# A change to a kernel

A Trainium2 kernel in raw Bass. Each change is traced through the code before it is run; then its result is given, and at the end why.

## The inputs

From the reference program:

~~~python
D_MODEL = 1024
BATCH = 1
SEQ = 256
DEPTH = 1
GRID_W = 64
CTX_LEN = 256
EPS = 1e-6
DN_HEADS = 4
DN_DK = 128
DN_DV = 128
DN_KEY = DN_HEADS * DN_DK
DN_VAL = DN_HEADS * DN_DV
DN_CONV = 3
CHUNK = 64
SC_WIDTH = 512
SC_CONV = 3
FN_GROUPS = 4
FN_GROUP_DIM = 128
FN_WIDTH = FN_GROUPS * FN_GROUP_DIM
N_BRANCH = 3
D_FF = ((8 * D_MODEL // 3 + 255) // 256) * 256
IN_SIZES = (2 * DN_KEY + DN_VAL, DN_VAL, 4 * DN_HEADS, 3 * SC_WIDTH, FN_WIDTH)
N_IN = 2 * DN_KEY + DN_VAL + DN_VAL + 4 * DN_HEADS + 3 * SC_WIDTH + FN_WIDTH
DEPTH_2 = 2
HEAD_DIM = 64
ROPE_BASE = 10000.0
CHUNK_2 = 128
D_RET = D_MODEL // 2
D_MLSTM = D_MODEL // 2
H_RET = D_RET // HEAD_DIM
H_MLSTM = D_MLSTM // HEAD_DIM
CONV_W = 3
AB_IN = 4 * D_RET + 4 * D_MLSTM + 4 * H_MLSTM
AB_SPLITS = tuple(int(s) for s in np.cumsum([D_RET] * 4 + [D_MLSTM] * 4))
H_ATTN = D_MODEL // HEAD_DIM
H_KV = 4
GQA_G = H_ATTN // H_KV
WINDOW = 128
BLK = 128
ATTN_IN = D_MODEL + 2 * H_KV * HEAD_DIM
def setup_inputs(seed=0):
    out = dict(first_inputs(seed))
    for name, value in second_inputs(seed + 1).items():
        if name != "x":
            out[name + "_2"] = value
    return out
def setup_inputs(seed=0):
    import zlib
    import numpy as np
    out = dict(_drawn_inputs(seed))
    spreads = {}
    factors = {'ctx': 12.032,
     'c_ctx': 20.693,
     'norm1_g': 6.198,
     'dn_a_log': 2.978,
     'dn_onorm_g': 35.307,
     'b_gate': 8.0,
     'norm2_g': 8.0,
     'final_g': 2.683,
     'norm_w_2': 5.555,
     'ret_norm_w_2': 8.0,
     'mlstm_conv_b_2': 64.0,
     'mlstm_norm_w_2': 46.26,
     'attn_q_norm_w_2': 21.458,
     'attn_k_norm_w_2': 8.0,
     'attn_sink_2': 8.0}
    for name, (base, spread) in spreads.items():
        noise = np.random.default_rng([zlib.crc32(name.encode()), seed]).standard_normal(out[name].shape)
        drawn = base * np.exp(spread * noise) if base else spread * noise
        out[name] = jnp.asarray(drawn.astype(out[name].dtype))
    for name, factor in factors.items():
        out[name] = (out[name] * factor).astype(out[name].dtype)
    return out
~~~

## The kernel

This version passes the check below. Parts that the changes do not touch are left out, as marked.

~~~python
import numpy as np
import concourse.bass as bass
import concourse.mybir as mybir
F32 = mybir.dt.float32
F32R = mybir.dt.float32r
ALU = mybir.AluOpType
ACT = mybir.ActivationFunctionType
AX = mybir.AxisListType
P = 128
D = 1024
KD = D // P
L = 256
T = 2 * L
CH = 128
NC = T // CH
GRID = 64
FF = ((8 * D // 3 + 255) // 256) * 256
KF = FF // P
BANKS = 8
RAW = 3
# ... lines 21 to 27 stand in the diff
LV = 7
MOD_LEVELS = (1, 3, 5)
SMALL = {}
_n = 0
for _name, _w in (("cvec", 32), ("bmod", 144), ("gain", 48), ("fing", 8), ("bgate", 24), ("dconv", 36),
# ... lines 33 to 42 left out
        n += w
    return at, n
CALL, NCALL = _columns((("ident", P), ("mean_d", P), ("ones", P), ("mean_128", P), ("mean_64", P), ("big_f", P),
                        ("big_b", P)))
# ... lines 47 to 54 stand in the diff
ALL_POOL = ("z", "scc", "sx", "sb", "fn", "mg", "mv", "mo")
def make_plan():
    tile, chunks, entries, entry_of, fences = {}, [], [], {}, []
    def add(*key):
        tile[key] = len(tile)
    def chunk(name, i):
        chunks.append({"name": name, "i": i, "last": None, "entries": []})
    def direct(keys):
        for key in keys:
            add(*key)
        chunks[-1]["last"] = len(tile) - 1
    def entry(words, keys):
        c = chunks[-1]
        off = sum(entries[e]["words"] for e in c["entries"])
# ... lines 69 to 72 left out
        nth = sum(e["by"] == by for e in entries) + 1
        entries.append({"chunk": len(chunks) - 1, "off": off, "words": words, "by": by, "nth": nth})
    def split(name, i, keys, words=KD * P):
        chunk(name, i)
# ... lines 77 to 80 left out
    def load(name, i, keys):
        chunk(name, i)
# ... lines 83 to 88 left out
    def by_token(name, i, keys):
        chunk(name, i)
# ... lines 91 to 97 left out
    mods = [0]
    def mod(count=1):
        for _ in range(count):
            n = mods[0]
            if n < MODS:
                chunk("mod", n)
                direct([("modrow", n)])
# ... lines 105 to 110 stand in the diff
        add("sp", name)
    def ffn(name, early=None):
        for g, (k0, nk) in enumerate(GROUPS):
            if g == 2 and early:
                norm(early)
            for j in range(k0, k0 + nk):
# ... lines 117 to 119 left out
                    spread({"0": "a2", "1": "b2", "2": "c2"}[name])
                    mod(1 if name == "0" else 2)
                    use([("fa" + name, 0), ("fb" + name, 0)])
                else:
# ... lines 124 to 132 stand in the diff
        if mods[0] == MODS_FIRST - 1:
            spread("a1")
    for j in range(6):
        split("w_in", j, [("qkv", 2 * j), ("qkv", 2 * j + 1)])
# ... lines 137 to 139 left out
        what, i = (("z", 0), ("scc", 0), ("sx", 0), ("sb", 0), ("fn", 0))[(j - 6) // 2][0], 2 * (j % 2)
# ... lines 141 to 155 left out
    for b, (gate, y) in enumerate((("g1", "ysc"), ("g2", "yfn"))):
# ... lines 157 to 160 left out
        for j in range(2):
            chunk("w_scfn", 2 * b + j)
            direct([(y, 4 * j + i) for i in range(4)])
    fence()
    for s in range(NC + 1):
        two, past = (2 * s, 2 * s + 1), (2 * s - 2, 2 * s - 1)
        if s < NC:
            for n in two:
# ... lines 169 to 177 stand in the diff
                add("V", n)
            for n in past:
                if s > 2:
# ... lines 181 to 218 left out
    for j in range(2):
        chunk("w_dn_out", j)
# ... lines 221 to 234 left out
        what, i = ("rq", "rk")[j // 2], 2 * (j % 2)
# ... lines 236 to 260 left out
        what, i = ("mq", "mk")[j // 2], 2 * (j % 2)
# ... lines 262 to 362 left out
def build(nc, dram, out):
    tile, chunks, entries, entry_of, fences = make_plan()
# ... lines 365 to 367 left out
    def sb(name, shape, at=None, dt=F32):
        n = int(np.prod(shape[1:]))
        start = words[0] if at is None else at
        assert start + n <= limit, (name, start + n, limit)
        if at is None:
            words[0] += n
        return nc.alloc_sbuf_tensor_at(name, list(shape), dt, offset=base + 4 * start)
    raw = [sb(f"raw{i}", [P, SLOT]) for i in range(RAW)]
# ... lines 376 to 385 left out
    mods = sb("mods", [P, 3, 48, 2])
    coef = sb("coef", [P, 6, KD, 2])
# ... lines 388 to 401 left out
    arena = words[0]
    def S(name):
        a, b = SMALL[name]
        return small[:, a:b]
# ... lines 406 to 440 left out
    Tmc = sb("d_Tmc", [P, 2, 4, 64], a2 + 1024 * DB.index("Tm"))
    TTc = sb("d_TTc", [P, 2, 4, 64], a2 + 1024 * DB.index("Tm") + 512)
    Yc = sb("d_Yc", [P, 2, 4, 64], a2 + 1024 * DB.index("Y"))
# ... lines 444 to 449 stand in the diff
    zsave = sb("zsave", [P, 4, L], h_at - 4096)
    RM = sb("RM", [P, T], h_at - 4096 + 1024)
    GT = sb("GT", [P, NC, P], h_at - 4096 + 1536)
# ... lines 453 to 526 left out
    landed = [nc.alloc_semaphore(f"landed{i}") for i in range(RAW)]
# ... lines 528 to 533 left out
    def sem(name):
        if name not in named:
            named[name] = nc.alloc_semaphore(name)
        return named[name]
    def full(eng, *key):
        eng.wait_ge(psum_full, tile[key] + 1)
    def evacuated(eng, *key):
        eng.wait_ge(bank_free[tile[key] % BANKS], tile[key] // BANKS + 1)
    def bank(*key):
        return ps[:, tile[key] % BANKS, :]
    def free(ins, *key):
# ... lines 545 to 550 stand in the diff
        x = entries[e]
        return raw[x["chunk"] % RAW][:, x["off"]:x["off"] + x["words"]]
    def splitter(one):
        done = [0]
# ... lines 555 to 562 left out
    def linker(eng, who, s):
        def link(ins):
            own[who] += 1
            ins.then_inc(s, 1)
            eng.wait_ge(s, own[who])
# ... lines 568 to 572 left out
    def softplus_act(act, link, name, r, midway=None):
# ... lines 574 to 581 left out
        V = nc.vector
# ... lines 583 to 592 left out
    def scan_dve(dve, src, dst, op, start, done):
        V = nc.vector
        for d in range(2):
            rr = slice(32 * d, 32 * d + 32)
            turn = 1 if d == 0 else -1
            for c in range(NC):
                tk = slice(CH * c, CH * c + CH)
                ins = V.tensor_tensor_scan(dst[rr, tk][:, ::turn], CA("ones")[rr, :], src[rr, tk][:, ::turn], start,
# ... lines 601 to 603 left out
    HALF = (slice(0, 64), slice(64, P))
    def groups_of(name):
        return {"a2": (2, 3), "b1c": (0, 1), "c2": (2, 3)}.get(name, (0, 1, 2, 3))
    def group_rows(name):
        gs = groups_of(name)
        return slice(32 * gs[0], 32 * gs[-1] + 32)
# ... lines 610 to 618 left out
    def _(sp):
        sp.dma_start(small[:, 0:NSMALL], dram["small"]).then_inc(sem("small_in"), 16)
        sp.dma_start(call[:], dram["const_all"]).then_inc(sem("small_in"), 16)
        sp.dma_start(res_c[:], dram["ctx"]).then_inc(sem("x_in"), 16)
        sp.dma_start(res_l[:], dram["x"]).then_inc(sem("x_in"), 16)
        for n, ch in enumerate(chunks):
            if n >= RAW:
# ... lines 626 to 633 stand in the diff
                sp.dma_start(c1[:], dram["const_1"]).then_inc(sem("c1_in"), 16)
            if (ch["name"], ch["i"]) == ("ffn_in0", 0):
                full(sp, "ydn", KD - 1)
                sp.dma_start(res_c[:], dram["ctx_2"]).then_inc(sem("ctx2_in"), 16)
                sp.dma_start(c2[:], dram["const_2"]).then_inc(sem("ctx2_in"), 16)
            if (ch["name"], ch["i"]) == ("w_at", 0):
                full(sp, "fo1", 3 * KD - 1)
                sp.dma_start(window[:], dram["window"]).then_inc(sem("window_in"), 16)
        evacuated(sp, "fo2", 3 * KD - 1)
        sp.dma_start(out, res_l[:]).then_inc(sem("stored"), 16)
        sp.wait_ge(sem("stored"), 16)
    @block.gpsimd
    def _(pool):
        link = linker(pool, "pool", pool_own)
# ... lines 648 to 657 left out
        for s in range(NC):
            for lv in range(1, LV - 1):
                for d in range(2):
# ... lines 661 to 669 left out
                    nc.gpsimd.tensor_tensor(Xc[:, d, lv % 2], Ac[:, d],
                                            mask.unsqueeze(1).to_broadcast([P, 4, 64]),
# ... lines 672 to 683 left out
        for s in range(NC):
            if s < 3:
                if s > 0:
                    full(pool, "RU", s - 1)
                for d, c in enumerate(chunk_of(s)):
                    kdec = tin2[:, 8 * d:8 * d + 8].unsqueeze(2).to_broadcast([P, 8, 64])
# ... lines 690 to 729 left out
    def _(pe):
# ... lines 731 to 750 left out
        def dense(key, xh, xl, nk, cols, before=None):
# ... lines 752 to 810 left out
        def mod(count=1):
            for _ in range(count):
                mod_one()
# ... lines 814 to 842 left out
        def latent_spread(key, src):
            b, rn = begin(*key), slice(64, P)
            for g in (2, 3):
                ins = nc.tensor.matmul(b[:, P * g:P * g + P], ident[rn, 32 * g:32 * g + 1].to_broadcast([64, P]),
                                       src[rn, :], start=True, stop=True)
            close(ins)
        def group_spread(key, src, heads=1):
            b = begin(*key)
            for g in range(4):
                rows = (slice(0, P),) if heads == 1 else HALF
                for e, h in enumerate(rows):
                    r = 32 * g + 16 * e
                    ins = nc.tensor.matmul(b[h, P * g:P * g + P], ident[:, r:r + 1].to_broadcast([P, h.stop - h.start]),
# ... lines 856 to 871 left out
        def dense_pair(keys, xh, xl, out_cols, name):
# ... lines 873 to 876 left out
            for k in range(KD):
                pe.wait_ge(sem(name + "_h"), k + 1)
                w = slice(P * k, P * k + P)
# ... lines 880 to 888 left out
        def ffn(nm, norm_name, halves, early=None, after=None):
            cols = slice(T - L * halves, T)
            xh, xl = lambda k: h_hi[:, k, cols], lambda k: h_lo[:, k, cols]
            for g, (k0, nk) in enumerate(GROUPS):
                if g == 2 and early:
                    norm(early)
                for j in range(k0, k0 + nk):
                    if j == 0:
                        mod()
                        spread(norm_name)
                        mod(1 if nm == "0" else 2)
                        dense_pair([("fa" + nm, 0), ("fb" + nm, 0)], xh, xl, cols, norm_name)
                    else:
                        for what in ("fa", "fb"):
# ... lines 903 to 909 stand in the diff
                    if g == 2 and after:
                        behind(after, m)
        pe.wait_ge(sem("small_in"), 32)
        norm("a1")
# ... lines 914 to 925 left out
        for what in ("z", "scc", "sx", "sb", "fn"):
# ... lines 927 to 981 left out
        def before_blocks(s):
            cs = chunk_of(s)
            for d in range(2):
                n, tk = 2 * s + d, slice(CH * cs[d], CH * cs[d] + CH)
# ... lines 986 to 988 left out
                for i in hh:
                    r = 32 * d + i
                    ins = nc.tensor.matmul(b[:, P * i:P * i + P], ident[:, r:r + 1].to_broadcast([P, P]), RM[:, tk],
                                           start=True, stop=True)
                close(ins)
            for d in range(2):
                n, tk = 2 * s + d, slice(CH * cs[d], CH * cs[d] + CH)
# ... lines 996 to 1039 left out
                                           start=True, stop=True)
                close(ins)
        for s in range(NC):
            two = (2 * s, 2 * s + 1)
# ... lines 1044 to 1052 stand in the diff
                b = begin("X0T", n)
                for i in hh:
                    for hf, h in enumerate(HALF):
# ... lines 1056 to 1060 left out
            for lv in range(1, LV - 1):
# ... lines 1062 to 1093 left out
                for n in two:
                    if lat and lv == 1:
                        tk = slice(CH * cs[n % 2], CH * cs[n % 2] + CH)
# ... lines 1097 to 1107 left out
                    ins = nc.tensor.matmul(b[near, 64 * i:64 * i + 64], B["A"][far, d, i, near],
                                           B["TT"][far, d, i, far], start=True, stop=True)
# ... lines 1110 to 1152 left out
        for what, i in (("rq", 2), ("rq", 3), ("rk", 0), ("rk", 1), ("rk", 2), ("rk", 3)):
            hdense((what, i), ALL)
        for what, src, x in (("rswq", "rq", lq), ("rswk", "rk", lk)):
# ... lines 1156 to 1414 left out
    def _(act):
        link = linker(act, "act", act_own)
        A = nc.scalar.activation
# ... lines 1418 to 1427 left out
        def mod(count=1):
            for _ in range(count):
                n = modn[0]
                modn[0] += 1
                if n < MODS:
                    full(act, "modrow", n)
                    free(A(modrow[:, n % 2, :], bank("modrow", n)[:, 0:256], ACT.Copy), "modrow", n)
        def square(name, k, nm_res, dst=sqh):
            for r, cc in nm_res:
                ins = A(dst[:, k, cc], r[:, k, :], ACT.Square)
# ... lines 1438 to 1446 left out
        def behind(name, m, of, nm_res, dst=sqh):
            for k in ((m - 2,) if m < KD - 1 else (m - 2, m - 1, m)):
                if k >= 0:
                    evacuated(act, *of(k))
                    square(name, k, nm_res, dst)
        def shift(name, nidx, nm_res):
            lay, sec = nidx // 2, 3 * (nidx % 2)
            for k in range(KD):
                act.wait_ge(sem(name + "_mul"), k + 1)
                for r, cc in nm_res:
                    v = 0 if r is res_l else 1
                    ins = A(h_hi[:, k, cc], hraw[:, k % 4, cc], ACT.Identity,
                            bias=mods[:, lay, 8 * sec + k, v:v + 1])
                ins.then_inc(sem(name + "_hi"), 1)
        def decay(d, n):
            if d + n == 0:
                act.wait_ge(sem("ctx2_in"), 32)
            if n < 8:
                A((Wd if d == 0 else Wb)[:, 4 * (n % 2) + n // 2, :], K2("dist_f" if d == 0 else "dist_b"), ACT.Exp,
                  scale=S("lgb")[:, 8 * d + n:8 * d + n + 1])
            else:
                A(QD[:, d, n - 8, :], K2("pos_f" if d == 0 else "pos_b"), ACT.Exp,
                  scale=S("lgp")[:, 2 * (n - 8) + d:2 * (n - 8) + d + 1])
        CT, LT = (res_c, slice(0, L)), (res_l, slice(L, T))
        def final_squares(k):
            A(sqh[:, k, L:T], res_l[:, k, :], ACT.Square)
            A(sqh[:, k, 0:L], res_l[:, k, :], ACT.Square, scale=S("fing")[:, k:k + 1]).then_inc(sem("b1_sq"), 1)
        def ffn(nm, halves, early=None, after=None):
            c0 = T - L * halves
            for g, (k0, nk) in enumerate(GROUPS):
# ... lines 1477 to 1480 left out
                for j in range(k0, k0 + nk + 1):
                    if g == 2 and early and j == k0 + 1:
                        full(act, "sp", early)
                        free(A(rstdc[:], bank("sp", early)[:, 0:L], ACT.Copy), "sp", early)
                    if j < k0 + nk:
                        ahead("fa" + nm, j)
                        full(act, "fa" + nm, j)
                        if j >= 4:
# ... lines 1489 to 1495 stand in the diff
                        A(gh[:, i - k0, c0:T], sil[:, i % 4, c0:T], ACT.Copy).then_inc(sem("g_hi" + nm), 1)
                for m in range(KD):
                    ahead("fo" + nm, KD * g + m, depth=min(SPLIT, KD * (3 - g) + 2 - m))
                    if nm == "0" and g < 2 and m < 6:
                        decay(g, 2 * m)
                        decay(g, 2 * m + 1)
                    if g == 2 and after == "c1":
                        behind(after, m, lambda k: ("fo" + nm, 2 * KD + k), (CT, LT))
# ... lines 1504 to 1509 left out
        A(S("cvec"), S("cvec"), ACT.Silu).then_inc(sem("cst_ready"), 1)
# ... lines 1511 to 1517 left out
        for m in range(13):
# ... lines 1519 to 1529 left out
            if m >= 1:
                i = m - 1
                dst = qk[:, i, :] if i < 8 else vT[:, i - 8, :]
                act.wait_ge(sem("conv_sum"), i + 1)
                if not 4 <= i < 8:
                    A(dst[:, 0:L], cy[:, i % 2, 0:L], ACT.Silu)
                A(dst[:, L:T].rearrange("p (r w) -> p r w", r=4),
                  cy[:, i % 2, L + 1:L + 1 + 4 * (GRID + 1)].rearrange("p (r w) -> p r w", r=4)[:, :, 0:GRID],
                  ACT.Silu).then_inc(sem("conv_done"), 1)
# ... lines 1539 to 1542 left out
        A(rows[0:64, 0, :], bank("ba", 0)[0:64, :], ACT.Identity, bias=S("dtb")[0:64, :]).then_inc(sem("dsp_x"), 1)
        A(RM[64:P, :], bank("ba", 0)[64:P, :], ACT.Sigmoid)
        ahead("z", 0)
        free(A(tiny[:, 0:1], S("alog"), ACT.Exp), "ba", 0)
        softplus_act(act, link, "dsp", rows[0:64, :, :], lambda: ahead("z", 1))
        m = 0
        for what in ("z", "scc", "sx", "sb", "fn"):
            for i in range(4):
# ... lines 1551 to 1569 left out
                if i % 2:
                    if what != "z":
                        full(act, "l2", m)
                        rr = slice(64 if m >= 4 else 0, P)
# ... lines 1574 to 1590 left out
        for c in range(NC):
            for what, dst in (("ktok", ktok), ("vtok", vtok)):
                full(act, what, c)
                free(A(dst[:, c], bank(what, c).rearrange("p (h e) -> p h e", h=4), ACT.Copy), what, c)
# ... lines 1595 to 1597 left out
        for gate, off, dst in (("g1", 8, gate0), ("g2", 16, sgate)):
            for m in range(8):
                ahead(gate, m)
                full(act, gate, m)
                free(A(dst[:, m, :], bank(gate, m)[:, 0:L], ACT.Sigmoid, bias=S("bgate")[:, off + m:off + m + 1]),
                     gate, m)
        def open_gate(m, how=ACT.Sigmoid):
            full(act, "g0", m)
            free(A(ogate[:, m, :], bank("g0", m)[:, 0:L], how, bias=S("bgate")[:, m:m + 1]), "g0", m)
        def decay_exp(s, d):
# ... lines 1608 to 1610 left out
            A(E2[s % 2][:, d], E2[s % 2][:, d], ACT.Exp, scale=-1.0).then_inc(sem("D"), 1)
# ... lines 1612 to 1618 left out
        for s in range(NC):
# ... lines 1620 to 1626 left out
                if s >= 2:
                    evacuated(act, "U", n - 4)
                A(eGl(s, d), GRb[:, d, :, end], ACT.Exp).then_inc(sem("eGl"), 1)
            for d in range(2):
# ... lines 1631 to 1639 stand in the diff
                for d in range(2):
                    n = 2 * s + d
                    h = HALF[d] if lv == LV - 1 else slice(0, P)
                    full(act, "Y", n, lv)
# ... lines 1644 to 1697 left out
        full(act, "sp", "b1")
        A(rfin[:], bank("sp", "b1")[:, L:T], ACT.Copy).then_inc(sem("fin_copied"), 1)
        mod(2)
        shift("b1", 2, (CT, LT))
        for what, dst, sc in (("rq", lq, 1.0), ("rk", lk, 0.125)):
# ... lines 1703 to 1745 left out
        def conv_silu(m):
            dst = lq[:, m, :] if m < 4 else lk[:, m - 4, :]
            act.wait_ge(sem("mconv_sum"), m + 1)
            A(dst.rearrange("p (r w) -> p r w", r=2),
              cy2[:, m % 2, 0:2 * (L + 1)].rearrange("p (r w) -> p r w", r=2)[:, :, 0:L], ACT.Silu,
              bias=S("mcb")[:, m:m + 1]).then_inc(sem("mconv_done"), 1)
# ... lines 1752 to 1771 left out
        A(scr[0:64, 0, :], scr[0:64, 1, :], ACT.Identity, bias=S("gatef")[0:64, :]).then_inc(sem("mlf_x"), 1)
# ... lines 1773 to 1803 left out
        for s in range(NC):
# ... lines 1805 to 1817 left out
            for d, c in enumerate(chunk_of(s)):
                n = 2 * s + d
                full(act, "MN", n)
                dst = mout[:, :, CH * c:CH * c + CH] if d == 0 else mback[c][:]
# ... lines 1822 to 1905 left out
    def _(dve):
        link = linker(dve, "dve", dve_own)
        V = nc.vector
# ... lines 1909 to 1916 left out
        def mod(count=1):
            for _ in range(count):
                n = modn[0]
                modn[0] += 1
                if 0 < n <= MODS:
                    n -= 1
                    full(dve, "modcol", n)
                    lay, c = n // 24, n % 24
                    o = 48 * lay + 2 * c
                    bias = S("bmod")[:, o:o + 2].unsqueeze(2).to_broadcast([P, 2, 2])
                    parts = bank("modcol", n)[:, 0:256].rearrange("p (m j r) -> p m r j", m=2, j=4)[:, :, 0:2, :]
                    link(V.tensor_reduce(mods[:, lay, 2 * c:2 * c + 2, :], parts, AX.X, ALU.add))
                    free(V.tensor_tensor(mods[:, lay, 2 * c:2 * c + 2, :], mods[:, lay, 2 * c:2 * c + 2, :], bias,
                                         ALU.add), "modcol", n)
                    if c in (7, 19):
                        evacuated(dve, "modcol", n)
                        i = 2 * lay + (c == 19)
                        sec = 1 if c == 7 else 4
# ... lines 1935 to 1940 stand in the diff
            V.reciprocal(rc[rows_n, :], rc[rows_n, :]).then_inc(sem(name + "_rc"), 1)
        def norm(name, idx, halves):
            lay, sec = idx // 2, 3 * (idx % 2)
            full(dve, "sp", name)
            if name == "b1":
                dve.wait_ge(sem("fin_copied"), 1)
            for k in range(KD + 1):
                if k < KD:
                    if k >= 4:
                        dve.wait_ge(sem(name + "_h"), k - 3)
                    for r, cc in halves:
                        v = 0 if r is res_l else 1
                        by = cfin[:, k:k + 1] if (name, v) == ("b1", 0) else coef[:, idx, k, v:v + 1]
                        root_inv = bank("sp", name)[:, cc]
                        if name == "b1":
                            root_inv = bank("sp", name)[:, 0:L] if v == 0 else rstdc[:]
# ... lines 1957 to 1959 left out
                    if k == KD - 1:
                        free(V.memset(rdone[:], 0.0), "sp", name)
                if k > 0:
                    i = k - 1
                    dve.wait_ge(sem(name + "_hi"), i + 1)
                    for r, cc in halves:
                        v = 0 if r is res_l else 1
                        ins = V.scalar_tensor_tensor(h_lo[:, i, cc], hraw[:, i % 4, cc],
                                                     mods[:, lay, 8 * sec + i, v:v + 1],
                                                     h_hi[:, i, cc].bitcast(F32), ALU.add, ALU.subtract)
                    ins.then_inc(sem(name + "_h"), 1)
        CT, LT = (res_c, slice(0, L)), (res_l, slice(L, T))
        def ffn(nm, lay, halves, early=None):
            c0 = T - L * len(halves)
            for g, (k0, nk) in enumerate(GROUPS):
# ... lines 1975 to 1977 left out
                for j in range(k0, k0 + nk + 1):
                    if j == 0:
                        mod(2 if nm == "0" else 3)
# ... lines 1981 to 1991 stand in the diff
                        V.tensor_tensor(gl[:, i - k0, c0:T], sil[:, i % 4, c0:T],
# ... lines 1993 to 1998 stand in the diff
                    for i, (r, cc) in enumerate(halves):
                        v = 0 if r is res_l else 1
                        ins = V.scalar_tensor_tensor(r[:, m, :], bank("fo" + nm, KD * g + m)[:, cc],
                                                     mods[:, lay, 40 + m, v:v + 1], r[:, m, :], ALU.mult, ALU.add)
                    free(ins, "fo" + nm, KD * g + m)
# ... lines 2004 to 2010 left out
        def conv(dst, src, w, n):
            link(V.tensor_scalar(dst[:, 0:n], src[:, 0:n], w[:, 0:1], None, ALU.mult))
            link(V.scalar_tensor_tensor(dst[:, 0:n], src[:, 1:n + 1], w[:, 1:2], dst[:, 0:n], ALU.mult, ALU.add))
            return V.scalar_tensor_tensor(dst[:, 0:n], src[:, 2:n + 2], w[:, 2:3], dst[:, 0:n], ALU.mult, ALU.add)
        for m in range(12):
# ... lines 2016 to 2020 left out
            conv(cy[:, m % 2, at:], cb[:, m % 3, at:], S("dconv")[:, 3 * m:3 * m + 3], n).then_inc(sem("conv_sum"), 1)
# ... lines 2022 to 2032 left out
        def l2norm(m):
            if m < 8:
                evacuated(dve, "l2", m)
                rr = slice(64 if m >= 4 else 0, P)
                V.reciprocal(l2c[rr, m % 2, :], l2c[rr, m % 2, :]).then_inc(sem("l2_inv"), 1)
            if m > 0:
                i = m - 1
                full(dve, "l2s", i)
                cc = slice(L if i >= 4 else 0, T)
                free(V.scalar_tensor_tensor(qk[:, i, cc], qk[:, i, cc], P ** -0.5 if i >= 4 else 1.0, bank("l2s", i)[:, cc],
                                            ALU.mult, ALU.mult), "l2s", i)
        for what in ("z", "scc"):
# ... lines 2045 to 2071 left out
            free(V.tensor_tensor(scy[:, i, :], bank("sb", i)[:, 0:L], scy[:, i, :], ALU.mult), "sb", i)
# ... lines 2073 to 2101 left out
        def outputs_and_state(s):
            if s >= 2:
                for d in range(2):
                    n, c = 2 * s + d, chunk_of(s)[d] - 2
                    full(dve, "O", n)
                    dst = oacc[:, :, CH * c:CH * c + CH]
                    src = bank("O", n).rearrange("p (h e) -> p h e", h=4)
                    if s == 2:
                        free(V.tensor_copy(dst, src), "O", n)
                    else:
                        if d == 0:
                            evacuated(dve, "O", 5)
                        free(V.tensor_tensor(dst, dst, src, ALU.add), "O", n)
# ... lines 2115 to 2123 left out
        for s in range(NC):
# ... lines 2125 to 2138 left out
            for d in range(2):
                n, c = 2 * s + d, cs[d]
                dve.wait_ge(sem("D"), n + 1)
# ... lines 2142 to 2144 left out
                    ins = V.scalar_tensor_tensor(B["A"][:, d, i], bank("KK", n)[:, P * i:P * i + P], be,
                                                 E[:, d, i], ALU.mult, ALU.mult)
                free(ins, "KK", n)
                evacuated(dve, "KK", n)
                for h in HALF:
                    mask = K1("lev_f" if d == 0 else "lev_b")[h, 0:64].unsqueeze(1).to_broadcast([64, 4, 64])
                    ins = V.tensor_tensor(Xc[h, d, 0], B["A"][h, d, :, h], mask, ALU.mult)
                ins.then_inc(sem("x0_ready"), 1)
                for h in HALF:
                    ins = V.tensor_copy(Ac[h, d], B["A"][h, d, :, h])
                ins.then_inc(sem("blocks"), 1)
# ... lines 2156 to 2163 stand in the diff
                idb = K1("id64").unsqueeze(1).to_broadcast([P, 4, 64])
                free(V.tensor_tensor(TTc[:, d], idb, bank("X0T", n)[:, 0:256].rearrange("p (h e) -> p h e", h=4),
                                     ALU.subtract), "X0T", n)
            if s > 0:
# ... lines 2168 to 2176 left out
            def beside(lv, d):
# ... lines 2178 to 2185 left out
                if lv == 3:
                    bet = GT[:, c, 64 + 4 * d:68 + 4 * d].unsqueeze(2).to_broadcast([P, 4, P])
                    V.tensor_tensor(B["vb"][:, d], vtok[:, c], bet, ALU.mult)
                if lv == 4:
                    dve.wait_ge(sem("D"), n + 1)
                    kds = tiny[:, 176 + 4 * d:180 + 4 * d].unsqueeze(2).to_broadcast([P, 4, P])
# ... lines 2192 to 2282 left out
        for what, x, rdy in (("rswq", lq, "rq_ready"), ("rswk", lk, "rk_ready")):
# ... lines 2284 to 2311 left out
        for s in range(NC):
# ... lines 2313 to 2316 left out
            for what, d in jobs:
                c = cc[d]
                full(dve, what, s)
                dst = rout[:, :, CH * c:CH * c + CH]
# ... lines 2321 to 2386 left out
        for s in range(NC):
            for d, c in enumerate(chunk_of(s)):
# ... lines 2389 to 2391 left out
                mp = tin3[rr, 40:41]
# ... lines 2393 to 2452 left out
        def divisors(s):
            if s == 0:
                dve.wait_ge(sem("eN_ready"), 1)
                link(V.tensor_scalar(eN[:], eN[:], S("unused"), None, ALU.max))
# ... lines 2457 to 2481 left out
        for i in range(5):
            if i < 4:
                head_root("mss", "msp", i)
            if i > 0:
                head_gain(mout, "msp", S("mn"), "mout_ready", i - 1)
        ahead("abo", 0, depth=2)
# ... lines 2488 to 2494 left out
        def project(what, lay, halves):
            for m in range(KD):
                ahead(what, m, depth=min(SPLIT, KD + 2 - m))
                full(dve, what, m)
                for r, cc in halves:
                    v = 0 if r is res_l else 1
                    src = bank(what, m)[:, cc] if len(halves) == 2 else bank(what, m)[:, 0:L]
                    ins = V.scalar_tensor_tensor(r[:, m, :], src, mods[:, lay, 16 + m, v:v + 1], r[:, m, :],
                                                 ALU.mult, ALU.add)
                free(ins, what, m)
        dve.wait_ge(sem("x2_ready"), 8)
        project("abo", 1, (CT, LT))
# ... lines 2507 to 2512 stand in the diff
        def rotate(x, sw, z):
            t = artmp[:, z % 2, :]
            full(dve, *sw)
# ... lines 2516 to 2519 left out
        V.tensor_scalar(nsink, S("sink"), -1.0, None, ALU.mult)
        V.tensor_scalar(nqnw, S("qnw"), -1.0, None, ALU.mult).then_inc(sem("neg_ready"), 1)
# ... lines 2522 to 2583 left out
def _feat(a):
    return a.reshape(-1, P).T
def _chunks(w, cols=512):
    k, n = w.shape
    return np.ascontiguousarray(w.reshape(k // P, P, n // cols, cols).transpose(2, 1, 0, 3)).reshape(
        n // cols, P, k // P * cols)
def _tiles(w):
# ... lines 2591 to 2596 stand in the diff
    i = np.arange(P)
    eye = np.eye(P)
    low = i[:, None] >= i[None, :]
    half = i // 64
# ... lines 2601 to 2605 left out
    put(ca, CALL, "mean_d", 1.0 / D)
# ... lines 2607 to 2617 left out
    put(c1, C1, "lev_f", np.concatenate([np.tile(m[0:64, 0:64], (2, 1)) for m in lev], 1))
    put(c1, C1, "lev_b", np.concatenate([np.tile(m[0:64, 0:64].T, (2, 1)) for m in lev], 1))
    put(c1, C1, "id64", np.tile(np.eye(64), (2, 1)))
    ang = 2 * np.pi * (i[:, None] * i[None, :] % P) / P
    put(c1, C1, "dft_ch", np.concatenate([np.cos(ang), np.sin(ang)], 1))
# ... lines 2623 to 2626 left out
    put(c1, C1, "dft_tok", np.concatenate([ct[0:P], st[0:P], ct[P:], st[P:]], 1))
# ... lines 2628 to 2631 left out
    angles = np.concatenate([(tok // GRID)[:, None].astype(f) * inv, (tok % GRID)[:, None].astype(f) * inv], 1)
# ... lines 2633 to 2645 left out
    put(c2, C2, "pos_f", np.broadcast_to(i + 1.0, (P, P)))
    put(c2, C2, "pos_b", np.broadcast_to(P - i * 1.0, (P, P)))
# ... lines 2648 to 2653 left out
    put(c2, C2, "pair", pair.reshape(P, 4 * P))
    put(c2, C2, "pairx", pairx.reshape(P, 4 * P))
    put(c2, C2, "hot", np.arange(40)[None, :] == 7)
    return [x.astype(np.float32) for x in (ca, c1, c2, win.reshape(P, 4 * L))]
def layout(a):
# ... lines 2659 to 2667 left out
    cv[:, 1, :, 1] = _feat(a["c_ctx_2"])
    put("cvec", cv.reshape(P, 32))
    put("bmod", np.concatenate([_feat(a["b_mod"][0]), _feat(a["ada_b_2"][0]), _feat(a["ada_b_2"][1])], 1))
    put("gain", np.concatenate([_feat(x) for x in (a["norm1_g"][0], a["norm2_g"][0], a["norm_w_2"][0, 0],
# ... lines 2672 to 2675 left out
    put("dconv", a["dn_conv_w"][0].reshape(3, 12, P)[:, keys_first].transpose(2, 1, 0).reshape(P, 36))
    put("sconv", a["sc_conv_w"][0].reshape(3, 4, P).transpose(2, 1, 0).reshape(P, 12))
    put("onorm", a["dn_onorm_g"][0][:, None])
    for d in range(2):
        put("alog", a["dn_a_log"][0, d][:, None], slice(32 * d, 32 * d + 4))
        put("dtb", a["dn_dt_bias"][0, d][:, None], slice(32 * d, 32 * d + 4))
    put("eps", EPS)
    put("eps64", 64 * EPS)
    put("lgp", a["ret_log_gamma_2"][0].reshape(2, 4, 2, 1).repeat(64, 3).transpose(2, 3, 1, 0).reshape(P, 8))
    put("lgb", np.broadcast_to(a["ret_log_gamma_2"][0].reshape(1, 16), (P, 16)))
    put("mconv", a["mlstm_conv_w_2"][0].reshape(3, 8, P).transpose(2, 1, 0).reshape(P, 24))
    put("mcb", _feat(a["mlstm_conv_b_2"][0]))
    gate_b = a["mlstm_gate_b_2"][0]
    for d in range(2):
        put("gateb", gate_b[2 * d][:, None], slice(32 * d, 32 * d + 8))
        put("gatef", gate_b[2 * d + 1][:, None], slice(32 * d, 32 * d + 8))
    put("retn", _feat(a["ret_norm_w_2"][0]))
    put("mn", _feat(a["mlstm_norm_w_2"][0]))
    put("qnw", np.concatenate([a["attn_q_norm_w_2"][0]] * 2)[:, None])
    put("knw", np.concatenate([a["attn_k_norm_w_2"][0]] * 2)[:, None])
    heads = [8 * (i // 4) + 4 * e + i % 4 for i in range(8) for e in range(2)]
    put("sink", np.broadcast_to(a["attn_sink_2"][0][heads], (P, 16)))
# ... lines 2698 to 2702 left out
    row = np.arange(P)
    put("unused", ((row % 32 >= 8) | (row % 32 // 2 % 2 != row // 32 % 2))[:, None])
    put("poscol", np.stack([P - 1.0 - np.arange(P), np.arange(P) * 1.0], 1))
    ca, c1, c2, window = _constants()
    ab = a["ab_w_in_2"][0]
    mg = np.zeros((D, P), f)
# ... lines 2709 to 2711 left out
    q_cols = at[:, 0:D].reshape(D, 16, 64)[:, heads].reshape(D, D)
    o_rows = a["attn_w_out_2"][0].reshape(16, 64, D)[heads].reshape(D, D)
    w_in = a["w_in"][0]
    ba = np.zeros((D, P), f)
# ... lines 2716 to 2719 left out
    w_in_cols = np.concatenate([w_in[:, 512:1024], w_in[:, 0:512], w_in[:, 1024:2048], w_in[:, o + 512:o + 1024], w_in[:, o + 1024:o + 1536],
                                w_in[:, o:o + 512], w_in[:, o + 1536:o + 2048]], 1)
    wg = a["w_gate"][0]
    order = [wg[:, D:2 * D], wg[:, 2 * D:3 * D], wg[:, 0:D]]
    def ffn_in(w):
        return _tiles(w.reshape(D, 2, KF, P).transpose(0, 2, 1, 3).reshape(D, 2 * FF))
# ... lines 2726 to 2732 stand in the diff
        "w_dn_out": _chunks(a["w_dn_out"][0], 512),
        "w_o": _tiles(a["w_o"][0]),
        "w_ab": _tiles(np.concatenate([ab[:, 0:1024], ab[:, 1536:3072], ab[:, 3584:4096]], 1)),
        "w_abv": np.concatenate([_chunks(ab[:, 1024:1536], 256), _chunks(ab[:, 3072:3584], 256)]),
        "w_abo": _tiles(a["ab_w_out_2"][0]),
        "w_at": _tiles(np.concatenate([q_cols, at[:, D:D + 256]], 1)), "w_atv": _chunks(at[:, D + 256:], 256),
        "w_ato": _tiles(o_rows),
    }
    for nm, w1, w2 in (("0", a["w_ffn_in"][0], a["w_ffn_out"][0]), ("1", a["ffn_w_in_2"][0], a["ffn_w_out_2"][0]),
                       ("2", a["ffn_w_in_2"][1], a["ffn_w_out_2"][1])):
        arrays["ffn_in" + nm] = ffn_in(w1)
        for g, (k0, nk) in enumerate(GROUPS):
            arrays["ffn_out%s_%d" % (nm, g)] = _tiles(w2[P * k0:P * (k0 + nk)])
    return arrays
def kernel(**inputs):
# ... lines 2748 to 2750 left out
    arrays, dram = {}, {}
    for name, a in layout({k: np.asarray(v) for k, v in inputs.items()}).items():
        a = np.ascontiguousarray(a)
        arrays["in_" + name] = a
        dram[name] = nc.dram_tensor("in_" + name, a.shape, mybir.dt.from_np(a.dtype), kind="ExternalInput").ap()
    out = nc.dram_tensor("out_y", [P, KD, L], F32, kind="ExternalOutput").ap()
    build(nc, dram, out)
    r = run_bass_kernel_spmd(nc, [arrays], core_ids=[0])
    y = r.results[0]["out_y"]
    return np.ascontiguousarray(y.transpose(1, 0, 2)).reshape(D, L).T.reshape(1, L, D)
~~~

## The check

Each version is built for the chip and then run in the instruction-level simulator with its race detector on. The run must end, and the outputs must be finite and agree with the reference within bounds. A version can fail by a data race, a semaphore race, a deadlock, NaN or inf, wrong values, a read of memory that it has not written, or a refusal by the build. The simulator fills memory that was never written with NaN and refuses most reads of bytes that still belong to an earlier tile.

## Change 1, to the kernel above

~~~diff
--- before.py
+++ after.py
@@ -21,7 +21,9 @@
 SLOT = KD * 256
 SPLIT = 3
 GROUPS = ((0, 8), (8, 8), (16, 6))
-MODS = 3 * 24
+MODS = 2 * 24
+ROW_MODS = 24
+BOTH = 8
 MODS_FIRST = 9
 EPS = 1e-6
 BIG = 1e30
@@ -47,8 +49,14 @@
 C1, NC1 = _columns((("lev_f", (LV - 1) * 64), ("lev_b", (LV - 1) * 64), ("id64", 64), ("dft_ch", 2 * P), ("dft_tok", 4 * L)))
 C2, NC2 = _columns((("rope_c", L), ("rope_s", L), ("swap", P), ("dist_f", P), ("dist_b", P),
                     ("keep_f", P), ("keep_b", P), ("pos_f", P), ("pos_b", P), ("pair", 4 * P), ("pairx", 4 * P), ("hot", 40)))
-def sprinkled(nm, j):
-    return {"1": (4, 10, 18), "2": (2,)}.get(nm, ()).count(j)
+def row_chunk(nm, what, i):
+    if nm != "1":
+        return None
+    if what == "out":
+        return 21 + i if i < 3 else None
+    if 1 <= i <= 2 * BOTH:
+        return i // 2 if i % 2 else BOTH + i // 2 - 1
+    return i - 1 if i > 2 * BOTH else None
 RETENTION_NORM = ((), (("rss", 0),), (("rss", 1), ("rsp", 0), ("rss", 2)), (("rsp", 1), ("rss", 3), ("rsp", 2)))
 MLSTM_NORM = ((("mss", 0), ("mss", 1), ("msp", 0)),
               (("mss", 2), ("msp", 1), ("mss", 3), ("msp", 2), ("msp", 3)))
@@ -105,6 +113,9 @@
             if 0 < n <= MODS:
                 add("modcol", n - 1)
             mods[0] += 1
+    def rows_mod(c):
+        if c is not None:
+            chunk("rmod", c)
     def norm(name):
         add("ss", name)
     def spread(name):
@@ -124,9 +135,10 @@
                     split("ffn_in" + name, j, [("fa" + name, j), ("fb" + name, j)])
                 if g == 2 and early and j == k0:
                     spread(early)
-                mod(sprinkled(name, j))
+                rows_mod(row_chunk(name, "in", j))
             for mp in range(KD // 2):
                 split("ffn_out%s_%d" % (name, g), mp, [("fo" + name, KD * g + 2 * mp + i) for i in range(2)], nk * P)
+                rows_mod(row_chunk(name, "out", KD // 2 * g + mp))
     norm("a1")
     for _ in range(MODS_FIRST):
         mod()
@@ -169,9 +181,7 @@
                 add("GR", n)
             for n in two:
                 add("KK", n)
-        if s == 0:
-            mod(4)
-        else:
+        if s > 0:
             for n in past:
                 add("W", n)
             for n in past:
@@ -444,6 +454,8 @@
     Ac = sb("d_Ac", [P, 2, 4, 64], a2 + 1024 * DB.index("Y") + 512)
     eGl = lambda s, d: tiny[:, (160, 184)[s % 2] + 4 * d:(164, 188)[s % 2] + 4 * d]
     oacc = sb("oacc", [P, 4, L], a2 + 7168)
+    cjunk = sb("cjunk", [P, 2, D], arena + 12288)
+    cond = sb("cond", [P, 2, D], arena + 14336)
     GRb = sb("GRb", [P, 2, 4, CH], arena + 9216)
     St = sb("St", [P, 2, 4, P], a2 + 8192)
     ogate = sqh[:, :, 0:L]
@@ -545,6 +557,10 @@
         ins.then_inc(bank_free[tile[key] % BANKS], 1)
     def chunk_landed(eng, n):
         eng.wait_ge(landed[n % RAW], 16 * (n // RAW + 1))
+    rmods = [ch["i"] for ch in chunks if ch["name"] == "rmod"]
+    rmod_at = {ch["i"]: n for n, ch in enumerate(chunks) if ch["name"] == "rmod"}
+    def summed(eng, c):
+        eng.wait_ge(sem("row_sums"), sum(4 if x < BOTH else 2 for x in rmods[:rmods.index(c) + 1]))
     def entry_split(eng, e):
         eng.wait_ge(lo_ready[entries[e]["by"]], entries[e]["nth"])
     def part(e):
@@ -626,8 +642,13 @@
                 old = chunks[n - RAW]
                 if old["last"] is not None:
                     sp.wait_ge(psum_full, old["last"] + 1)
+                if old["name"] == "rmod":
+                    summed(sp, old["i"])
                 for e in old["entries"]:
                     entry_split(sp, e)
+            if n == rmod_at[rmods[0]]:
+                full(sp, "abo", KD - 1)
+                sp.dma_start(cond[:], dram["cond"]).then_inc(sem("cond_in"), 16)
             src = dram[ch["name"]][ch["i"]]
             sp.dma_start(raw[n % RAW][:, 0:src.shape[1]], src).then_inc(landed[n % RAW], 16)
             if n == MODS_FIRST + 4:
@@ -903,7 +924,6 @@
                             dense((what + nm, j), xh, xl, KD, cols)
                     if g == 2 and early and j == k0:
                         spread(early)
-                    mod(sprinkled(nm, j))
                 for m in range(KD):
                     dense(("fo" + nm, KD * g + m), lambda k: gh[:, k, cols], lambda k: gl[:, k, cols], nk, cols,
                           (lambda k: pe.wait_ge(sem("g_split" + nm), k0 + k + 1)) if m == 0 else None)
@@ -1044,9 +1064,7 @@
             lat = s >= 2
             cs = chunk_of(s)
             before_blocks(s)
-            if s == 0:
-                mod(4)
-            else:
+            if s > 0:
                 new_values(s - 1)
             for n in two:
                 pe.wait_ge(sem("x0_ready"), n + 1)
@@ -1489,7 +1507,9 @@
                             act.wait_ge(sem("g_split" + nm), j - 3)
                         free(A(sil[:, j % 4, c0:T], bank("fa" + nm, j)[:, c0:T], ACT.Silu), "fa" + nm, j)
                         ahead("fb" + nm, j)
-                        mod(sprinkled(nm, j))
+                        if (nm, j) == ("1", 0):
+                            act.wait_ge(sem("cond_in"), 16)
+                            A(cond[:], cond[:], ACT.Silu).then_inc(sem("cond_ready"), 1)
                     if j > k0:
                         i = j - 1
                         evacuated(act, "fb" + nm, i)
@@ -1631,9 +1651,7 @@
                 decay_exp(s, d)
                 if s > 0:
                     weights_out(2 * s - 2 + d)
-            if s == 0:
-                mod(4)
-            else:
+            if s > 0:
                 for d in range(2):
                     values_out(2 * s - 2 + d)
             for lv in range(1, LV):
@@ -1935,6 +1953,28 @@
                         g = S("gain")[:, 8 * i:8 * i + 8].unsqueeze(2).to_broadcast([P, KD, 2])
                         link(V.scalar_tensor_tensor(coef[:, i], mods[:, lay, 8 * sec:8 * sec + 8, :], 1.0, g,
                                                     ALU.add, ALU.mult))
+        def row_sums(c):
+            if c is None:
+                return
+            n = rmod_at[c]
+            dve.wait_ge(sem("cond_ready"), 1)
+            chunk_landed(dve, n)
+            if c != rmods[0]:
+                summed(dve, rmods[rmods.index(c) - 1])
+            for e in range(2):
+                o = 2 * c + e
+                w = raw[n % RAW][:, D * e:D * e + D]
+                for v in ((1, 0) if c < BOTH else (0,)):
+                    dst = w if v == 0 else cjunk[:, e, :]
+                    V.tensor_tensor_reduce(dst, w, cond[:, v, :], 1.0, S("bmod")[:, 96 + o:97 + o],
+                                           ALU.mult, ALU.add, mods[:, 2, o, v:v + 1]).then_inc(sem("row_sums"), 1)
+            if c in (7, 19):
+                summed(dve, c)
+                k, vv = (4, slice(0, 2)) if c == 7 else (5, slice(0, 1))
+                sec = 8 if c == 7 else 32
+                g = S("gain")[:, 8 * k:8 * k + 8].unsqueeze(2).to_broadcast([P, KD, vv.stop])
+                link(V.scalar_tensor_tensor(coef[:, k, :, vv], mods[:, 2, sec:sec + 8, vv], 1.0, g,
+                                            ALU.add, ALU.mult))
         def inverse(name):
             rows_n = group_rows(name)
             evacuated(dve, "ss", name)
@@ -1981,11 +2021,11 @@
                     if j < k0 + nk:
                         ahead("fa" + nm, j)
                         ahead("fb" + nm, j)
+                        row_sums(row_chunk(nm, "in", j))
                         evacuated(dve, "fa" + nm, j)
                         full(dve, "fb" + nm, j)
                         free(V.tensor_tensor(sil[:, j % 4, c0:T], bank("fb" + nm, j)[:, c0:T], sil[:, j % 4, c0:T],
                                              ALU.mult), "fb" + nm, j)
-                        mod(sprinkled(nm, j))
                     if j > k0:
                         i = j - 1
                         dve.wait_ge(sem("g_hi" + nm), i + 1)
@@ -1993,6 +2033,8 @@
                                         gh[:, i - k0, c0:T].bitcast(F32), ALU.subtract).then_inc(sem("g_split" + nm), 1)
                 for m in range(KD):
                     ahead("fo" + nm, KD * g + m, depth=min(SPLIT, KD * (3 - g) + 2 - m))
+                    if m % 2:
+                        row_sums(row_chunk(nm, "out", KD // 2 * g + m // 2))
                     full(dve, "fo" + nm, KD * g + m)
                     if g:
                         evacuated(dve, "fo" + nm, KD * (g - 1) + m)
@@ -2156,8 +2198,6 @@
                 dve.wait_ge(sem("x0_ready"), n + 1)
                 idb = K1("id64").unsqueeze(1).to_broadcast([P, 4, 64])
                 V.tensor_tensor(Tmc[:, d], idb, Xc[:, d, 0], ALU.subtract).then_inc(sem("t_init"), 1)
-            if s == 0:
-                mod(4)
             for d in range(2):
                 n = 2 * s + d
                 full(dve, "X0T", n)
@@ -2507,6 +2547,7 @@
         inverse("b2")
         norm("b2", 3, (CT, LT))
         ffn("1", 1, (CT, LT))
+        summed(dve, rmods[-1])
         inverse("c1")
         norm("c1", 4, (CT, LT))
         mod(3)
@@ -2591,6 +2632,9 @@
     k, n = w.shape
     return np.ascontiguousarray(w.reshape(k // P, P, n // 256, 2, P).transpose(2, 1, 3, 0, 4)).reshape(
         n // 256, P, 2 * k)
+def _rows(w):
+    k, n = w.shape
+    return np.ascontiguousarray(w.T.reshape(n // 256, 2, P, k).transpose(0, 2, 1, 3)).reshape(n // 256, P, 2 * k)
 def _tokens(x):
     return np.ascontiguousarray(x.T.reshape(KD, P, -1).transpose(1, 0, 2))
 def _constants():
@@ -2726,7 +2770,9 @@
     arrays = {
         "small": sm, "const_all": ca, "const_1": c1, "const_2": c2, "window": window,
         "x": _tokens(a["x"][0]), "ctx": _tokens(a["ctx"][0]), "ctx_2": _tokens(a["ctx_2"][0]),
-        "mod": np.concatenate([_chunks(w, 256) for w in (a["w_mod"][0], a["ada_w_2"][0], a["ada_w_2"][1])]),
+        "mod": np.concatenate([_chunks(w, 256) for w in (a["w_mod"][0], a["ada_w_2"][0])]),
+        "rmod": _rows(a["ada_w_2"][1]),
+        "cond": np.stack([np.broadcast_to(x, (P, D)) for x in (a["c_2"][0], a["c_ctx_2"])], 1),
         "w_in": _tiles(w_in_cols), "w_ba": _chunks(ba, P), "w_mg": _chunks(mg, P),
         "w_scfn": np.concatenate([_chunks(a["w_sc_out"][0], 512), _chunks(a["w_fn_out"][0], 512)]),
         "w_gate": _tiles(np.concatenate(order, 1)),
~~~

### Trace

1. Hunks in order.
- Constants: `MODS` 72 to 48. `ROW_MODS`, `BOTH` and `row_chunk` replace `sprinkled`.
- Plan: `rows_mod` adds raw chunks "rmod" after `ffn_in1` and `ffn_out1_g` chunks. `mod(sprinkled)` and `mod(4)` at s=0 are dropped.
- SBUF: `cjunk` at arena+12288, `cond` at arena+14336, 2048 words each.
- Helpers: `rmods`, `rmod_at`, `summed` over semaphore `row_sums`.
- SP: slot wait on `summed`, and a `cond` DMA at the first rmod chunk.
- PE: mods removed. ACT: mods removed, Silu on `cond` added.
- DVE: `row_sums`, its calls in `ffn`, mods removed, final `summed`.
- Host: `_rows`, "rmod", "cond", shorter "mod".

2. Does `row_chunk` cover 24 chunks once? Odd j=1..15 give 0..7. Even j=2..16 give 8..15. j=17..21 give 16..20. Out indices 0,1,2 give 21,22,23. Plan order: j=1..7 gives 0,8,1,9,2,10,3; then 21,22,23; then j=8..15 gives 11,4,12,5,13,6,14,7; j=16 gives 15; then 16..20. All 24 once.

3. Does DVE visit them in that order? `row_sums(row_chunk(nm, "in", j))` runs for `j < k0 + nk`. `if m % 2: row_sums(row_chunk(nm, "out", KD // 2 * g + m // 2))` at g=0 gives out index 0,1,2,3 at m=1,3,5,7, hence 21,22,23,None. Same order.

4. `row_sums` values. Chunks below 8 do 2 e × 2 v = 4 increments, the others 2. `summed` adds `4 if x < BOTH else 2` over the prefix: chunk 0 gives 4, chunk 8 gives 6, chunk 1 gives 10; the last, 20, gives 8*4+16*2 = 64. Only DVE increments it, in order. Closed.

5. Data layout. `_rows`: `w.T.reshape(24, 2, P, 1024)` transposed puts column 256c+128e+p at partition p, block e. DVE reads `raw[n % RAW][:, D * e:D * e + D]`, width 2048 = `SLOT`, and writes `mods[:, 2, 2c+e, v]`, the same feature order as `_feat` bias columns 96+o, up to 143 of 144. `cond` index 0 is `c_2` and index 1 `c_ctx_2`, matching v = 0 for `res_l`; Silu matches the Silu of `cvec`. Closed.

6. Are v=1 values missing where needed? Chunks 0..7 hold sections 0 and 1, which norm c1 reads for both halves. Sections 2 to 5 get v=0 only. `"c2": (2, 3)` in `groups_of` and `coef` k=5 with `slice(0, 1)` fit latent-only use. The call of `project` for layer 2 is left out; the output is `res_l` only, and the printed `c2` rows are latent.

7. Are the coefs formed after their inputs? At c=7, chunks 4,5,6 have been summed, and the scale is mods 8..15: complete. At c=19, chunks 16..19 are complete, scale 32..39. `summed(dve, c)` precedes the read, and `link` follows. Shapes [P,8,2] and [P,8,1] match `g`. After ffn 1, `summed(dve, rmods[-1])` covers the mods. ACT's `shift` waits `c1_mul` from DVE, later in DVE order. Closed.

8. In-place write of raw. For c<8 the order `(1, 0)` reads w into `cjunk` first, then overwrites w at v=0. The last reader is that instruction itself. Element by element, input and output coincide. `tensor_tensor` has no 2-port mode by the Trainium skill's VectorE page, whose overlap warning concerns partial overlap in such modes. Reuse of `cjunk[:, e]` by the next chunk follows `summed` of the previous. All operands start at partition 0, so the two SBUF inputs share a quadrant. A pointer scalar as the seed is a [P,1] fp32 operand, of the kind that page allows; the build's signature is not printed.

9. Slot reuse. SP for chunk n+3 waits `summed(sp, old["i"])` before its DMA. DVE's `chunk_landed` for n has therefore passed before `landed[n % RAW]` can grow again. The full 16 is waited for. No semaphore race.

10. Can the three raw slots deadlock? Order at j: in_j = n, rmod = n+1, in_{j+1} = n+2, rmod = n+3, in_{j+2} = n+4. Chunk n+4 needs rmod n+1 summed, which DVE does after `ahead("fb1", j)`. The body of `splitter` is left out. If depth 3 counts the entry itself, fb_j reaches fa_{j+1} and fb_{j+1}, both in n+2, whose slot predecessor n-1 was summed at j-1. If it reached fa_{j+2} and DVE owned that entry, DVE would wait for ever. The printed depth `KD * (3 - g) + 2 - m` does not settle it; this stays the open risk.

11. The same test at the group edge, under the first reading. fb_7 reaches fo 0 and 1, one chunk, predecessor rmod of j=6: done. At m=2, entries to fo 4 need chunk out_2, whose predecessor is rmod 21, summed at m=1. At m=1, entries to fo 3 lie in out_1: available. Within a group, rmod_j itself needs in_{j-1} split, its high part done by ACT in the previous trips and its low part by DVE or GpSimd. Closed under that reading.

12. The `cond` load. SP reaches the first rmod after in1_0 and in1_1, then waits `full(sp, "abo", KD - 1)`. abo 7 on PE needs splits reaching at most chunks issued before. ACT waits `cond_in` at j=0 after freeing fa 0, and DVE needs `cond_ready` only at j=1. No cycle: SP's wait there depends on the split of in1_0 and on abo only.

13. Does `cond`/`cjunk` overlap live data in ffn 1? The DMA starts after the last abo matmul, when the operands that PE reads there are dead. Offsets of `sil`, `gh`, `gl`, `h_hi` against arena+12288..16384 are left out, so no collision is shown. After ffn 1, DVE waits for all sums before c1.

14. Do the remaining mods arrive in time? Passing code needed layer 2's chunk 7 (n=55) by norm c1, so at least 57 calls; removing 4+3 leaves 50, and 49 finish n=47. At b2 the old count is at least 57-6=51, now 47; coef c=19 (n=43) needs 45. With ffn 1's three calls 50 are reached before fo. The count at b1 depends on left-out lines; it needs 33.

15. Removal is symmetric: plan, PE, ACT and DVE all lose `mod(4)` and the sprinkled ones. Each modrow/modcol pair dropped shifts banks, and `tile % BANKS` is recomputed on all sides. At s=0, X0T now follows KK directly; DVE frees KK before it needs X0T, and PE's `x0_ready` wait is met from KK alone. No cycle.

16. Weighing: semaphores, order, layout and indices all close. The riskiest access is DVE's read and in-place write of raw slots, closed by `summed(sp, old["i"])`. Residual risks are split-ahead depth against three slots, and the overlay of `cond`. The forecast is a pass.

Verdict before the run: it passes the check (chance of passing: 74 in 100).

### Result

The version passed the check. It also gave the right result on a Trainium2 chip.

## Why change 1 passed

A near version failed with a data race:

~~~text
RaceCondition: Single-core race (core 0)
WRITE(cjunk_107) without proper synchronization with prior op WRITE(cjunk_107) which is DVE instruction #1172, but this WRITE is only synchronized with DVE instructions through #1167.
[cut]
~~~

From that version to this one:

~~~diff
--- before.py
+++ after.py
@@ -455,5 +455,5 @@
     eGl = lambda s, d: tiny[:, (160, 184)[s % 2] + 4 * d:(164, 188)[s % 2] + 4 * d]
     oacc = sb("oacc", [P, 4, L], a2 + 7168)
-    cjunk = sb("cjunk", [P, D], arena + 13312)
+    cjunk = sb("cjunk", [P, 2, D], arena + 12288)
     cond = sb("cond", [P, 2, D], arena + 14336)
     GRb = sb("GRb", [P, 2, 4, CH], arena + 9216)
@@ -1960,9 +1960,11 @@
             dve.wait_ge(sem("cond_ready"), 1)
             chunk_landed(dve, n)
+            if c != rmods[0]:
+                summed(dve, rmods[rmods.index(c) - 1])
             for e in range(2):
                 o = 2 * c + e
                 w = raw[n % RAW][:, D * e:D * e + D]
                 for v in ((1, 0) if c < BOTH else (0,)):
-                    dst = w if v == 0 else cjunk[:]
+                    dst = w if v == 0 else cjunk[:, e, :]
                     V.tensor_tensor_reduce(dst, w, cond[:, v, :], 1.0, S("bmod")[:, 96 + o:97 + o],
                                            ALU.mult, ALU.add, mods[:, 2, o, v:v + 1]).then_inc(sem("row_sums"), 1)
~~~

The easiest place to break is the discarded product of `tensor_tensor_reduce`. For c < `BOTH`, each chunk issues four DVE instructions, and the two with v = 1 write `cjunk`. The near version used one `cjunk[:]`, with no wait between e = 0 and e = 1, and, except after c = 7 and c = 19, no `summed` wait on the chunk before. Its message reports exactly this: a WRITE of `cjunk_107` after a WRITE by DVE #1172, synchronized only through #1167. The second writer is not numbered, so whether the pair lies within one chunk or across two stays open; the e = 0 and e = 1 writes of one chunk are the likely pair.

The gap within a chunk is closed here. `cjunk[:, e, :]` gives the two writes of a chunk separate bytes. Before any later chunk, `summed(dve, rmods[rmods.index(c) - 1])` waits for all earlier sums, 4 or 2 increments per chunk.

The deciding rule comes from the message: issue order on DVE does not order two writes of the same bytes; a wait or an explicit drain must cover the first. The Trainium skill's VectorE page supports the need for a semaphore only for a same-engine read after a write. No printed line reads `cjunk`, so harm from the near version on a chip is doubtful and was not run. The raw slots are kept by `summed(sp, old["i"])`.

The trace in hindsight. The forecast was right. Step 8 came nearest: reuse of `cjunk[:, e]` follows `summed`. It never said that the e index is what separates the two v = 1 writes within a chunk, and step 16 ranked the raw slots as riskiest instead.
Step 15 is false in "PE's `x0_ready` wait is met from KK alone": DVE also waits `dve.wait_ge(sem("D"), n + 1)` before it. No cycle follows.
Step 8 carried `tensor_tensor`'s mode rule over to `tensor_tensor_reduce`, an inference.
Steps 10 and 11 rested on the left-out `splitter` body, steps 12 and 13 on left-out readers and offsets, step 14 on left-out `mod` calls. The pass settles that the split depth does not deadlock and that no overlay collision or late mod shows up in a wrong result.

To carry over. When a fused reduce must write a discarded full-size output, treat that scratch as real memory: check that each two writes of it on the same engine either use different bytes or have a wait or an explicit drain covering the first, within one loop trip as well as across trips.
